# Reordering of the TensorE work for the sample-attention steps among the mixing-projection chunks

A Trainium2 kernel in raw Bass, reviewed for correctness before it was run.

## The reference

~~~python
import math, functools
import jax, jax.numpy as jnp
from jax import lax
import numpy as np
D_MODEL = 1024
BATCH = 1
SEQ = 1024
DEPTH = 1
DEC_BATCH = 8
DEC_SEQ = 4
PAST_LEN = 1024
PAGE_SIZE = 128
N_BRANCH = 4
BR_WIDTH = D_MODEL // 4
CHUNK = 128
A_GROUPS = 4
A_GDIM = BR_WIDTH // A_GROUPS
SC_WIDTH = 3
CF_WIDTH = 31
SB_HEADS = 4
SB_HDIM = BR_WIDTH // SB_HEADS
SB_BIAS_INIT = -6.0
Q_BLOCK = 128
D_FF = 2816
FFN_CONV = 3
PLE_DIM = 256
EPS = 1e-6
A_COLS = 2 * BR_WIDTH
B_COLS = 3 * BR_WIDTH
C_COLS = 2 * BR_WIDTH
D_COLS = 3 * BR_WIDTH
G_COLS = N_BRANCH * D_MODEL
IN_COLS = A_COLS + B_COLS + C_COLS + D_COLS + G_COLS
SPLITS = (A_COLS, A_COLS + B_COLS, A_COLS + B_COLS + C_COLS, A_COLS + B_COLS + C_COLS + D_COLS)
kernel_name = "hybrid_gated_branch_decoder_step"
def rmsnorm(x, g):
    xf = x.astype(jnp.float32)
    y = xf * lax.rsqrt(jnp.mean(xf * xf, axis=-1, keepdims=True) + EPS)
    return (y * g.astype(jnp.float32)).astype(x.dtype)
def layernorm(x, g, b):
    xf = x.astype(jnp.float32)
    mu = jnp.mean(xf, axis=-1, keepdims=True)
    var = jnp.mean(jnp.square(xf - mu), axis=-1, keepdims=True)
    y = (xf - mu) * lax.rsqrt(var + EPS)
    return (y * g.astype(jnp.float32) + b.astype(jnp.float32)).astype(x.dtype)
def causal_dwconv(x, w, prev):
    K = w.shape[0]
    xp = jnp.concatenate([prev.astype(x.dtype), x], axis=1)
    y = lax.conv_general_dilated(xp, w[:, None, :].astype(x.dtype), window_strides=(1,), padding='VALID',
                                 dimension_numbers=('NWC', 'WIO', 'NWC'), feature_group_count=x.shape[-1])
    return y, xp[:, xp.shape[1] - (K - 1):]
def chunk_mix(v, w_sp, b_sp, T):
    Bn, L, _ = v.shape
    vc = v.reshape(Bn, L // T, T, A_GROUPS, A_GDIM)
    w = jnp.where(jnp.tril(jnp.ones((T, T), bool)), w_sp[:, :T, :T], 0.0).astype(v.dtype)
    s = jnp.einsum('gts,bcsgd->bctgd', w, vc) + b_sp[:, :T].T[:, :, None].astype(v.dtype)
    return s.reshape(Bn, L, BR_WIDTH)
def stick_breaking(q, k, v, q_pos, bias):
    z = jnp.einsum('bqhd,bkhd->bhqk', q, k).astype(jnp.float32) * (SB_HDIM ** -0.5) \
        + bias.astype(jnp.float32)[None, :, None, None]
    k_pos = jnp.arange(k.shape[1])
    mask = k_pos[None, :] < q_pos[:, None]
    log_fail = jnp.where(mask, jax.nn.log_sigmoid(-z), 0.0)
    later = lax.cumsum(log_fail, axis=3, reverse=True) - log_fail
    a = jnp.where(mask, jnp.exp(jax.nn.log_sigmoid(z) + later), 0.0)
    return jnp.einsum('bhqk,bkhd->bqhd', a.astype(v.dtype), v)
def sb_prompt(q, k, v, bias):
    Bn, S = q.shape[:2]
    def blk(i):
        qb = lax.dynamic_slice_in_dim(q, i * Q_BLOCK, Q_BLOCK, axis=1)
        return stick_breaking(qb, k, v, i * Q_BLOCK + jnp.arange(Q_BLOCK), bias)
    o = lax.map(blk, jnp.arange(S // Q_BLOCK))
    return jnp.moveaxis(o, 0, 1).reshape(Bn, S, SB_HEADS, SB_HDIM)
def sb_sample(q, k, v, bias, cache_k, cache_v, page_table):
    Bn, T = q.shape[:2]
    past_k = cache_k[page_table].reshape(Bn, -1, SB_HEADS, SB_HDIM)
    past_v = cache_v[page_table].reshape(Bn, -1, SB_HEADS, SB_HDIM)
    past_len = past_k.shape[1]
    k_all = jnp.concatenate([past_k.astype(k.dtype), k], axis=1)
    v_all = jnp.concatenate([past_v.astype(v.dtype), v], axis=1)
    return stick_breaking(q, k_all, v_all, past_len + jnp.arange(T), bias)
def _layer(x, p, prev_b, prev_c, prev_f, attend, chunk_len,
           g_mix, w_in, ln_v_g, ln_v_b, w_sp, b_sp, conv_b_w, conv_c_w, ln_c_g, ln_c_b, sb_bias,
           w_br, w_o, g_ffn, w_up, ffn_conv_w, w_down, g_ple, w_ple_gate, w_ple):
    Bn, T, _ = x.shape
    h = rmsnorm(x, g_mix)
    a_in, b_in, c_in, d_in, gate_in = jnp.split(h @ w_in, SPLITS, axis=-1)
    u, va = jnp.split(jax.nn.gelu(a_in), 2, axis=-1)
    va = layernorm(va, ln_v_g, ln_v_b)
    out_a = u * chunk_mix(va, w_sp, b_sp, chunk_len)
    bg, cg, xb = jnp.split(b_in, 3, axis=-1)
    conv_b, new_b = causal_dwconv(cg * xb, conv_b_w, prev_b)
    out_b = bg * conv_b
    ca, cgate = jnp.split(c_in, 2, axis=-1)
    conv_c, new_c = causal_dwconv(ca * jax.nn.sigmoid(cgate), conv_c_w, prev_c)
    out_c = jax.nn.silu(layernorm(conv_c, ln_c_g, ln_c_b))
    q, k, v = [t.reshape(Bn, T, SB_HEADS, SB_HDIM) for t in jnp.split(d_in, 3, axis=-1)]
    out_d = attend(q, k, v, sb_bias).reshape(Bn, T, BR_WIDTH)
    branches = jnp.stack([out_a, out_b, out_c, out_d], axis=2)
    br = jnp.einsum('btkc,kcd->btkd', branches, w_br)
    gates = jax.nn.sigmoid(gate_in).reshape(Bn, T, N_BRANCH, D_MODEL)
    x = x + jnp.sum(gates * br, axis=2) @ w_o
    up, new_f = causal_dwconv(rmsnorm(x, g_ffn) @ w_up, ffn_conv_w, prev_f)
    ga, gb = jnp.split(up, 2, axis=-1)
    x = x + (jax.nn.silu(ga) * gb) @ w_down
    x = x + jax.nn.sigmoid(rmsnorm(x, g_ple) @ w_ple_gate) * (p @ w_ple)
    return x, k, v, va, new_b, new_c, new_f
def setup_inputs(seed: int = 0) -> dict:
    key = jax.random.key(seed)
    ks = jax.random.split(key, 40)
    n_pages = PAST_LEN // PAGE_SIZE
    n_used = DEC_BATCH * n_pages
    n_phys = n_used + n_used // 4
    def nrm(k, shape, scale=1.0):
        return scale * jax.random.normal(k, shape, jnp.float32)
    def gain(k, shape):
        return 1.0 + 0.1 * jax.random.normal(k, shape, jnp.float32)
    page_table = jax.random.permutation(ks[7], n_phys)[:n_used].reshape(DEC_BATCH, n_pages).astype(jnp.int32)
    return {
        'x_prompt': nrm(ks[0], (BATCH, SEQ, D_MODEL)),
        'x_sample': nrm(ks[1], (DEC_BATCH, DEC_SEQ, D_MODEL)),
        'p_prompt': nrm(ks[2], (DEPTH, BATCH, SEQ, PLE_DIM)),
        'p_sample': nrm(ks[3], (DEPTH, DEC_BATCH, DEC_SEQ, PLE_DIM)),
        'cache_k': nrm(ks[4], (DEPTH, n_phys, PAGE_SIZE, SB_HEADS, SB_HDIM)),
        'cache_v': nrm(ks[5], (DEPTH, n_phys, PAGE_SIZE, SB_HEADS, SB_HDIM)),
        'page_table': page_table,
        'state_conv_b': nrm(ks[8], (DEPTH, DEC_BATCH, SC_WIDTH - 1, BR_WIDTH), 0.5),
        'state_conv_c': nrm(ks[9], (DEPTH, DEC_BATCH, CF_WIDTH - 1, BR_WIDTH), 0.5),
        'state_ffn_conv': nrm(ks[10], (DEPTH, DEC_BATCH, FFN_CONV - 1, 2 * D_FF)),
        'g_mix': gain(ks[11], (DEPTH, D_MODEL)),
        'w_in': nrm(ks[12], (DEPTH, D_MODEL, IN_COLS), D_MODEL ** -0.5),
        'ln_v_g': gain(ks[13], (DEPTH, BR_WIDTH)),
        'ln_v_b': nrm(ks[14], (DEPTH, BR_WIDTH), 0.02),
        'w_sp': nrm(ks[15], (DEPTH, A_GROUPS, CHUNK, CHUNK), CHUNK ** -0.5),
        'b_sp': gain(ks[16], (DEPTH, A_GROUPS, CHUNK)),
        'conv_b_w': nrm(ks[17], (DEPTH, SC_WIDTH, BR_WIDTH), SC_WIDTH ** -0.5),
        'conv_c_w': nrm(ks[18], (DEPTH, CF_WIDTH, BR_WIDTH), CF_WIDTH ** -0.5),
        'ln_c_g': gain(ks[19], (DEPTH, BR_WIDTH)),
        'ln_c_b': nrm(ks[20], (DEPTH, BR_WIDTH), 0.02),
        'sb_bias': SB_BIAS_INIT + 0.1 * jax.random.normal(ks[31], (DEPTH, SB_HEADS), jnp.float32),
        'w_br': nrm(ks[21], (DEPTH, N_BRANCH, BR_WIDTH, D_MODEL), BR_WIDTH ** -0.5),
        'w_o': nrm(ks[22], (DEPTH, D_MODEL, D_MODEL), D_MODEL ** -0.5),
        'g_ffn': gain(ks[23], (DEPTH, D_MODEL)),
        'w_up': nrm(ks[24], (DEPTH, D_MODEL, 2 * D_FF), D_MODEL ** -0.5),
        'ffn_conv_w': nrm(ks[25], (DEPTH, FFN_CONV, 2 * D_FF), FFN_CONV ** -0.5),
        'w_down': nrm(ks[26], (DEPTH, D_FF, D_MODEL), D_FF ** -0.5),
        'g_ple': gain(ks[27], (DEPTH, D_MODEL)),
        'w_ple_gate': nrm(ks[28], (DEPTH, D_MODEL, D_MODEL), D_MODEL ** -0.5),
        'w_ple': nrm(ks[29], (DEPTH, PLE_DIM, D_MODEL), PLE_DIM ** -0.5),
        'g_final': gain(ks[30], (D_MODEL,)),
    }
def reference(x_prompt, x_sample, p_prompt, p_sample, cache_k, cache_v, page_table,
              state_conv_b, state_conv_c, state_ffn_conv,
              g_mix, w_in, ln_v_g, ln_v_b, w_sp, b_sp, conv_b_w, conv_c_w, ln_c_g, ln_c_b, sb_bias,
              w_br, w_o, g_ffn, w_up, ffn_conv_w, w_down, g_ple, w_ple_gate, w_ple, g_final):
    xp, xs = x_prompt, x_sample
    Bp, Bs, Ts = x_prompt.shape[0], x_sample.shape[0], x_sample.shape[1]
    kp, vp, cbp, ccp, cfp = [], [], [], [], []
    ks_, vs_, cvs, cbs, ccs, cfs = [], [], [], [], [], []
    for i in range(DEPTH):
        prm = (g_mix[i], w_in[i], ln_v_g[i], ln_v_b[i], w_sp[i], b_sp[i], conv_b_w[i], conv_c_w[i],
               ln_c_g[i], ln_c_b[i], sb_bias[i], w_br[i], w_o[i], g_ffn[i], w_up[i], ffn_conv_w[i], w_down[i],
               g_ple[i], w_ple_gate[i], w_ple[i])
        zb = jnp.zeros((Bp, SC_WIDTH - 1, BR_WIDTH), xp.dtype)
        zc = jnp.zeros((Bp, CF_WIDTH - 1, BR_WIDTH), xp.dtype)
        zf = jnp.zeros((Bp, FFN_CONV - 1, 2 * D_FF), xp.dtype)
        xp, k_, v_, _, nb, nc, nf = _layer(xp, p_prompt[i], zb, zc, zf, sb_prompt, CHUNK, *prm)
        kp.append(k_); vp.append(v_); cbp.append(nb); ccp.append(nc); cfp.append(nf)
        attend = functools.partial(sb_sample, cache_k=cache_k[i], cache_v=cache_v[i], page_table=page_table)
        xs, k_, v_, va, nb, nc, nf = _layer(xs, p_sample[i], state_conv_b[i], state_conv_c[i],
                                            state_ffn_conv[i], attend, Ts, *prm)
        ks_.append(k_); vs_.append(v_); cvs.append(va); cbs.append(nb); ccs.append(nc); cfs.append(nf)
    y_prompt = rmsnorm(xp, g_final)
    y_sample = rmsnorm(xs, g_final)
    return (y_prompt, y_sample,
            jnp.stack(kp), jnp.stack(vp), jnp.stack(cbp), jnp.stack(ccp), jnp.stack(cfp),
            jnp.stack(ks_), jnp.stack(vs_), jnp.stack(cvs), jnp.stack(cbs), jnp.stack(ccs), jnp.stack(cfs))
_drawn_inputs = setup_inputs
def setup_inputs(seed=0):
    import zlib
    import numpy as np
    out = dict(_drawn_inputs(seed))
    spreads = {}
    factors = {'ln_v_b': 2.929, 'ln_c_b': 8.0, 'sb_bias': 8.0, 'g_ple': 4.31}
    for name, (base, spread) in spreads.items():
        noise = np.random.default_rng([zlib.crc32(name.encode()), seed]).standard_normal(out[name].shape)
        drawn = base * np.exp(spread * noise) if base else spread * noise
        out[name] = __import__('jax').numpy.asarray(drawn.astype(out[name].dtype))
    for name, factor in factors.items():
        out[name] = (out[name] * factor).astype(out[name].dtype)
    return out
~~~

## The kernel before

This version passed the check below.

Parts that the change does not touch are left out, as marked.

~~~python
from contextlib import ExitStack
import numpy as np
import concourse.bass as bass
from concourse import mybir
F32 = mybir.dt.float32
F32R = mybir.dt.float32r
I32 = mybir.dt.int32
ALU = mybir.AluOpType
ACT = mybir.ActivationFunctionType
P = 128
D_MODEL = 1024
KT = D_MODEL // P
TP = 1024
NB, TS = 8, 4
NS = NB * TS
T = TP + NS
CH = T // 3
NCH = 3
PC = TP - 2 * CH
W = 256
HEADS, HD = 4, 64
D_FF = 2816
FT = D_FF // P
GROUPS = (5, 5, 4, 4, 4)
UPS = (6, 5, 4, 4, 3)
AHEAD = (0, 5, 4, 5, 4)
N_PAGES, PAGE = 8, 128
N_PHYS = 80
EPS = 1e-6
N_MIX = 20
N_GATE = 32
QC = 512
NEG = -1.0e30
CW = 31
LB = 2 + TP + NB * (2 + TS)
LC = (CW - 1) + TP + NB * (CW - 1 + TS)
# ... lines 37 to 44 left out
def hybrid_layer(nc, d):
    units = units_of_prompt()
    NU = len(units)
    STEPS = NU + 1 + N_PAGES
    ctx = ExitStack()
    with ctx:
        def sem(name):
            return ctx.enter_context(nc.semaphore(name))
        base = 16512
        def at(name, shape, dt, offset):
            size = int(np.prod(shape[1:])) * 4
            assert offset % 32 == 0 and base + offset + size <= 229344, (name, offset, size)
            return nc.alloc_sbuf_tensor_at(name, shape, dt, offset=base + offset)
        w_raw = at("w_raw", [P, 2, 1280], F32, 0)
# ... lines 59 to 71 left out
        X = at("X", [P, KT, T], F32, M0)
# ... lines 73 to 102 left out
        qbd = at("qbd", [P, 2, NB, 2, TS], F32, A0 + 3584)
        ptab = at("ptab", [1, NB * N_PAGES], I32, A0 + 4096)
        le_s = at("le_s", [P, 2, P], F32, Q0 + 19232)
        zb_s = at("zb_s", [P, 4, P], F32, Q0 + 20256)
# ... lines 107 to 145 left out
        ps = ctx.enter_context(nc.psum_tensor("ps", [P, 8, 512], F32))
# ... lines 147 to 168 left out
        sp_high = sem("sp_high")
        new_kept = sem("new_kept")
        z_full, z_read = sem("z_full"), sem("z_read")
        lch = sem("lch")
# ... lines 173 to 236 left out
        def d_tiles(ph):
            return sum(n for name, _, n, _ in phases[:ph] if name not in ("w_mix", "w_up"))
        UP = [3 + 2 * g for g in range(len(GROUPS))]
        DOWN = [4 + 2 * g for g in range(len(GROUPS))]
        PLE = len(phases) - 1
        DVE_LOWS = (3, 7)
# ... lines 243 to 258 left out
        def is_last(i):
            return units[i][2] == 0 if i < NU else i == STEPS - 1
        def on_diagonal(i):
            return units[i][2] * P >= units[i][1] * QC if i < NU else i == NU
        SLOTS = N_PAGES + 3
        def va_block(blk):
            return vaT[:, blk, :] if blk < 8 else vaT_new[0:NS, :]
        MM = 3 * KT
        SHARE = 4 * NCH * MM // NU
        def chunk_done_by(i):
            v, left = divmod(SHARE * i, MM)
            return (6 + (v - 1) // NCH, (v - 1) % NCH) if left == 0 and 1 <= v <= 4 * NCH else None
        def bufs(i):
            if i < NU:
# ... lines 273 to 277 left out
        def chains_before(i):
            return sum(1 for j in range(min(i, STEPS)) if is_last(j))
        def pages(engine, g, cache, ring, landed):
            page = N_PAGES - 1 - g
            for b in range(NB):
                phys = engine.value_load(ptab[0:1, b * N_PAGES + page:b * N_PAGES + page + 1],
                                         min_val=0, max_val=N_PHYS - 1)
                src = d[cache][bass.ds(phys, 1)].rearrange("a p n -> p (a n)")
# ... lines 286 to 288 left out
        def _(sp):
# ... lines 290 to 318 left out
            for n in range(8, 13):
                sp.wait_ge(w_split, n - 1)
                sp.dma_start(w_raw[:, n % 2, 0:1024], d["w_mix"][n]).then_inc(w_in[n % 2], 16)
            sp.wait_ge(new_kept, 1)
            for name, dst in (("lnv", lnv), ("wsp", wsp), ("bsp", bsp), ("bss", bss), ("wss", wss)):
                sp.dma_start(dst[:], d[name]).then_inc(mixc_in, 16)
# ... lines 325 to 328 left out
            tile_at = {0: 13, 2: 14, 3: 15, 5: 16, 6: 17, 8: 18, 9: 19}
            for s in range(SLOTS):
                if s in tile_at:
                    n = tile_at[s]
                    sp.wait_ge(w_split, n - 1)
                    sp.dma_start(w_raw[:, n % 2, 0:1024], d["w_mix"][n]).then_inc(w_in[n % 2], 16)
                if 2 <= s + 1 < N_PAGES:
                    sp.wait_ge(z_full, NU + s + 1)
                    keys_of(s + 1)
# ... lines 338 to 361 left out
        def _(pool):
# ... lines 363 to 379 left out
            def split(ph, p0=0, p1=None, norm=None):
# ... lines 381 to 383 left out
                if p0 == 0:
                    for j in range(2):
# ... lines 386 to 388 left out
                        one(0, j)
                        if norm is not None:
                            for c in ((0, 1), (2,))[j]:
                                lows(norm, c)
# ... lines 393 to 400 left out
            for i in range(-1, NU + 2):
                j = i + 1
                if j < NU:
                    w = width(j)
                    pool.wait_ge(sp_high, j + 1)
                    pool.tensor_tensor(spl_lo[:, j % 3, w], spl[:, j % 3, w], spl_hi[:, j % 3, w],
                                       ALU.subtract).then_inc(sp_ready, 1)
                if chunk_done_by(i) is not None and chunk_done_by(i)[1] == NCH - 1:
                    n = chunk_done_by(i)[0] + 2
                    pool.wait_ge(a_full, 3 * (n - 1))
# ... lines 411 to 422 left out
        def _(pe):
# ... lines 424 to 440 left out
            def a_tile(p, j, b, a, norm=None):
                for c in range(NCH):
                    if norm == 0 and c < 2:
                        for c1 in ((0, 1), (2,))[c]:
                            norm_sum(0, c1)
                    if c == 0:
                        pe.wait_ge(w_split, p * 2 + (b + j + 1))
                    if norm is not None:
                        for t in (6, 7):
                            pe.wait_ge(*lows_done(KT * (NCH * norm + c) + t))
# ... lines 451 to 460 left out
                            pe.wait_ge(w_split, n + 1)
                        pe.wait_ge(a_read, 3 * n + c - 2)
                    blk, kind = divmod(m, 3)
                    w_ = (w_lo if kind == 2 else w_hi)[:, n % 2, blk * P:(blk + 1) * P]
                    r_ = (h_lo if kind == 1 else h_hi)[:, blk, tokens(c)]
                    mm = pe.matmul(ps[:, c, 0:CH], w_, r_, start=(m == 0), stop=(m == MM - 1))
                    if m == MM - 1:
                        mm.then_inc(a_full, 1)
            def d_tile(j, dn, blocks, rhs_hi, rhs_lo, norm=None, first=None):
                for c in range(NCH):
                    if not (isinstance(dn, int) and dn == 0):
                        pe.wait_ge(d_read, dn * 3 + (c - 2))
                    if first is not None:
                        first(c)
                    product(j, blocks, lambda i: rhs_hi(i, c), lambda i: rhs_lo(i, c),
                            ps[:, 3 + c, 0:CH], d_full)
                    if norm is not None and c >= 1:
                        norm_sum(norm, c - 1)
                if norm is not None:
                    norm_sum(norm, NCH - 1)
            def transpose(src, n, bank):
                blk = n % 9
                w_ = P if blk < 8 else NS
                if n >= 2:
                    pe.wait_ge(tr_read, n - 1)
                for t in range(2):
                    mm = pe.transpose(ps[0:w_, bank, t * P:(t + 1) * P],
                                      src[:, t, blk * P:blk * P + w_], ident[:])
                mm.then_inc(tr_full, 1)
            pe.wait_ge(consts_in, 16 * 6)
            for n in range(6):
                a_tile(n // 2, n % 2, 0, n, norm=0 if n == 0 else None)
            pe.wait_ge(a_read, 18)
            for n in range(9):
                transpose(v, n, 6 + n % 2)
            pe.wait_ge(att_in, 16 * 6)
            pe.wait_ge(tr_read, 9)
            pe.wait_ge(qk_ready, 2)
            def scores(i):
                if i >= NU:
                    pe.wait_ge(z_read, i)
                elif i >= 2:
                    pe.wait_ge(z_read, i - 1)
                bank = z_bank(i)
                if i < NU:
                    h, qc, kb = units[i]
                    r = slice(HD * (h % 2), HD * (h % 2) + HD)
                    kc = slice(kb * P, (kb + 1) * P)
                    qs = slice(qc * QC + offset(i), (qc + 1) * QC)
                    mm = pe.matmul(ps[:, bank, width(i)], k[r, h // 2, kc], q[r, h // 2, qs],
                                   start=True, stop=True)
                elif i == NU:
                    pe.wait_ge(qk_ready, 2)
                    for hp in range(2):
                        mm = pe.matmul(ps[0:NS, bank, hp * 64:(hp + 1) * 64], k[:, hp, TP:T],
                                       qbd[:, hp].rearrange("p b h t -> p (b h t)"),
                                       start=True, stop=True)
                mm.then_inc(z_full, 1)
            def page_scores(i, piece):
                g = i - NU - 1
                hp, b = divmod(piece, NB)
                if piece == 0:
                    pe.wait_ge(z_read, i)
                    pe.wait_ge(kp_in[g % 2], 16 * NB * (g // 2 + 1))
                col = hp * 64 + b * 8
                mm = pe.matmul(ps[:, z_bank(i), col:col + 8],
                               k_pages[:, g % 2, b, hp * PAGE:(hp + 1) * PAGE],
                               qbd[:, hp, b].rearrange("p h t -> p (h t)"), start=True, stop=True)
                if piece == 2 * NB - 1:
                    mm.then_inc(z_full, 1)
            def chain_bank(i):
                return 3 + units[i][0] % 2 if i < NU else 3
            def later(i):
                pe.wait_ge(sp_ready, i + 1)
                n = keys(i)
                if i < NU:
                    out = ps[:, chain_bank(i), width(i)]
                    pe.matmul(out, tri_r[:], spl_hi[:, i % 3, width(i)], start=is_first(i),
                              stop=False, skip_group_check=True)
                    pe.matmul(out, tri_r[:], spl_lo[:, i % 3, width(i)], start=False,
                              stop=is_last(i), skip_group_check=True).then_inc(later_full, 1)
                    return
                pe.matmul(ps[:, chain_bank(i), width(i)], tri[0:n, :], bufs(i)[2][0:n, width(i)],
                          start=is_first(i), stop=is_last(i), skip_group_check=True
                          ).then_inc(later_full, 1)
            def rest(i):
                pe.wait_ge(t_ready, i + 1)
                if i < NU and not is_last(i):
                    for part in (spl_hi, spl_lo):
                        pe.matmul(ps[:, chain_bank(i), width(i)], comp_r[:],
                                  part[:, i % 3, width(i)], start=False, stop=False,
                                  skip_group_check=True)
                elif not is_last(i):
                    n = keys(i)
                    pe.matmul(ps[:, chain_bank(i), width(i)], comp[0:n, :],
                              bufs(i)[2][0:n, width(i)], start=False, stop=False,
                              skip_group_check=True)
            def values(i):
                pe.wait_ge(a_ready, i + 1)
                if is_first(i) and chains_before(i):
                    pe.wait_ge(o_read, chains_before(i))
                if i < NU:
                    h, qc, kb = units[i]
                    r = HD * (h % 2)
                    mm = pe.matmul(ps[r:r + HD, 7, width(i)], vT[:, kb, h * HD:(h + 1) * HD],
                                   av[:, i % 3, width(i)], start=is_first(i), stop=is_last(i),
                                   skip_group_check=True)
                elif i == NU:
                    for hp in range(2):
                        mm = pe.matmul(ps[:, 7, hp * 64:(hp + 1) * 64],
                                       vT_new[0:NS, hp * P:(hp + 1) * P],
                                       bufs(i)[3][0:NS, hp * 64:(hp + 1) * 64],
                                       start=(hp == 0), stop=False, skip_group_check=True)
                mm.then_inc(pv_done, 1)
            def page_values(i, piece):
                g = i - NU - 1
                hp, b = divmod(piece, NB)
                if piece == 0:
                    pe.wait_ge(a_ready, i + 1)
                    pe.wait_ge(vp_in, 16 * NB * (g + 1))
                col = hp * 64 + b * 8
                mm = pe.matmul(ps[:, 7, col:col + 8], v_pages[:, b, hp * P:(hp + 1) * P],
                               bufs(i)[3][:, col:col + 8], start=False, stop=is_last(i),
                               skip_group_check=True)
                if piece == 2 * NB - 1:
                    mm.then_inc(pv_done, 1)
            for i in range(-3, NU + 4):
                third = SHARE // 3
                if i + 3 < NU:
                    scores(i + 3)
                if 0 <= i < NU:
                    mix_part(SHARE * i, SHARE * i + third)
                    later(i)
                    mix_part(SHARE * i + third, SHARE * i + 2 * third)
                if i >= 4:
                    values(i - 4)
                if 1 <= i <= NU:
                    rest(i - 1)
                if 0 <= i < NU:
                    mix_part(SHARE * i + 2 * third, SHARE * (i + 1))
            def spatial(m):
                if m == 0:
                    pe.wait_ge(va_done, 9)
                    pe.wait_ge(tables_masked, 2)
                if m >= 2:
                    pe.wait_ge(mix_read, m - 1)
                if m < 4:
                    t, half = m // 2, m % 2
                    for c4 in range(4):
                        for g in range(2):
                            f = (2 * t + g) * 64
                            mm = pe.matmul(ps[64 * g:64 * g + 64, 4 + 2 * half,
                                              c4 * P:(c4 + 1) * P],
                                           vaT[:, 4 * half + c4, f:f + 64], wsp[:, 2 * t + g, :],
                                           start=True, stop=True)
                else:
                    for t in range(2):
                        for g in range(2):
                            f = (2 * t + g) * 64
                            mm = pe.matmul(ps[64 * g:64 * g + 64, 4, t * NS:(t + 1) * NS],
                                           vaT_new[0:NS, f:f + 64], wss[:, 2 * t + g, :],
                                           start=True, stop=True)
                mm.then_inc(mix_full, 1)
            for x in range(8 * NCH):
                s, second = divmod(x, 2)
                if not second and s < SLOTS:
                    if s == 0:
                        scores(NU)
                    elif s <= N_PAGES:
                        for m in range(2 * NB):
                            page_scores(NU + s, m)
                    if 2 <= s:
                        rest(NU + s - 2)
                    if 1 <= s <= N_PAGES + 1:
                        later(NU + s - 1)
                    if s == 2:
                        pe.wait_ge(new_kept, 1)
                        values(NU)
                    elif s > 2:
                        for m in range(2 * NB):
                            page_values(NU + s - 2, m)
                mix_part((4 * NCH + x) * MM, (4 * NCH + x + 1) * MM)
                if 1 <= x < 10:
                    if x == 1:
                        pe.wait_ge(va_act, 1)
                    transpose(va, x + 8, 4 + 2 * (x % 2))
                if 14 <= x < 19:
                    spatial(x - 14)
            for n in range(18, 20):
                a_tile(n // 2, n % 2, 0, n)
            pe.wait_ge(o_read, chains_before(STEPS))
            pe.wait_ge(z_read, STEPS)
            def norm_of_c(m):
                if m >= 2 * NCH:
                    return
                c = m // 2
                if m % 2 == 0:
                    pe.wait_ge(c_conv, 2)
                    for t in range(2):
                        mm = pe.matmul(ps[:, 6, 0:CH], mean256[:], cv[:, t, tokens(c)],
                                       start=(t == 0), stop=(t == 1))
                    mm.then_inc(c_mean, 1)
                else:
                    pe.wait_ge(c_sq, c + 1)
                    for t in range(2):
                        mm = pe.matmul(ps[:, 7, 0:CH], mean256[:], csq[:, t, :],
                                       start=(t == 0), stop=(t == 1))
                    mm.then_inc(c_var, 1)
            for br in range(4):
                s = br % 2
                pe.wait_ge(slot_ready, br + 1)
                def gate_and_branch(p, after=None):
                    for j in range(2):
                        a_tile(p, j, first_tile[1] + 8 * br, p * 2 + (N_MIX + 8 * br + j))
                        d_tile(j, p * 2 + (8 * br + j), (8, 9),
                               lambda i, c: slot_hi[:, s, i, tokens(c)],
                               lambda i, c: slot_lo[:, s, i, tokens(c)])
                        if after is not None:
                            after(p * 2 + j)
                if br == 2:
                    for p in range(KT // 2):
                        gate_and_branch(p, norm_of_c)
                    continue
                if br == 0:
                    pe.wait_ge(mix_read, 5)
                    gate_and_branch(0)
                with pe.Fori(1 if br == 0 else 0, KT // 2) as p:
                    gate_and_branch(p)
            def o_tile(p, j, norm=None, first=None):
                pe.wait_ge(w_split, p * 2 + (first_tile[2] + j + 1))
                d_tile(j, p * 2 + (d_tiles(2) + j), range(8),
                       lambda i, c: h_hi[:, i, tokens(c)], lambda i, c: h_lo[:, i, tokens(c)],
                       norm, first)
            o_tile(0, 0, first=lambda c: pe.wait_ge(m_ready, c + 1))
            o_tile(0, 1)
            with pe.Fori(1, KT // 2 - 1) as p:
                o_tile(p, 0)
                o_tile(p, 1)
            o_tile(KT // 2 - 1, 0)
            o_tile(KT // 2 - 1, 1, norm=1)
            for g, size in enumerate(GROUPS):
                if g == 0:
                    a_tile(0, 0, first_tile[UP[0]], normed_tiles(UP[0]), norm=1)
                    a_tile(0, 1, first_tile[UP[0]], normed_tiles(UP[0]) + 1)
                with pe.Fori(1 if g == 0 else 0, UPS[g]) as f:
                    for j in range(2):
                        a_tile(f, j, first_tile[UP[g]], f * 2 + (normed_tiles(UP[g]) + j))
                last = g == len(GROUPS) - 1
                where = hidden_slots(g)
                def down_tile(p, j, norm=None):
                    pe.wait_ge(w_split, p * 2 + (first_tile[DOWN[g]] + j + 1))
                    d_tile(j, p * 2 + (d_tiles(DOWN[g]) + j), range(size),
                           lambda i, c: hid_hi[:, where[i], tokens(c)],
                           lambda i, c: hid_lo[:, where[i], tokens(c)], norm)
                if last:
                    dn = d_tiles(DOWN[g])
                    pe.wait_ge(w_split, first_tile[DOWN[g]] + 1)
                    pe.wait_ge(hid_ready, FT - 1)
                    for half in range(2):
                        if half:
                            pe.wait_ge(hid_ready, FT)
                        for c in range(NCH):
                            if not half:
                                pe.wait_ge(d_read, dn * 3 + (c - 2))
                            for i in (range(size - 1, size) if half else range(size - 1)):
                                wh, wl = (w_[:, 0, i * P:(i + 1) * P] for w_ in (w_hi, w_lo))
                                hh, hl = (b[:, where[i], tokens(c)] for b in (hid_hi, hid_lo))
                                for n, (w_, r_) in enumerate(((wh, hh), (wh, hl), (wl, hh))):
                                    mm = pe.matmul(ps[:, 3 + c, 0:CH], w_, r_,
                                                   start=(i == 0 and n == 0),
                                                   stop=(half == 1 and n == 2))
                            if half:
                                mm.then_inc(d_full, 1)
                else:
                    pe.wait_ge(hid_ready, sum(GROUPS[:g + 1]))
                    down_tile(0, 0)
                down_tile(0, 1)
                with pe.Fori(1, KT // 2 - 1) as p:
                    down_tile(p, 0)
                    down_tile(p, 1)
                down_tile(KT // 2 - 1, 0)
                down_tile(KT // 2 - 1, 1, norm=2 if last else None)
            def embedding_tile(p, j, norm=None):
                a_tile(p, j, first_tile[PLE], p * 2 + (normed_tiles(PLE) + j), norm)
                if norm is not None:
                    pe.wait_ge(p_ready, 2)
                d_tile(j, p * 2 + (d_tiles(PLE) + j), (8, 9),
                       lambda i, c: p_hi[i][:, tokens(c)], lambda i, c: p_lo[i][:, tokens(c)])
            embedding_tile(0, 0, norm=2)
            embedding_tile(0, 1)
            with pe.Fori(1, KT // 2) as p:
                embedding_tile(p, 0)
                embedding_tile(p, 1)
            for c in range(NCH):
                norm_sum(3, c)
        @block.scalar
        def _(act):
            def square(n, i, c, x):
                act.wait_ge(n_add, i + (27 * n + 1))
                act.activation(norm_bufs[n][0][:, c, :], x, ACT.Square).then_inc(n_sq, 1)
            def squares_of_tile(n, p, j, done, count, chunks=range(NCH)):
                for c in chunks:
                    act.wait_ge(done, p * 6 + (count + 3 * j + c + 1))
                    square(n, p * 6 + (3 * j + c), c,
                           X[:, bass.ds(p * 2 + j, 1), tokens(c)].rearrange("p a n -> p (a n)"))
            def root(n, c):
                m = NCH * n + c
                act.wait_ge(n_sum, m + 1)
                act.activation(norm_bufs[n][2][:, c, :], ps[:, 6 + m % 2, 0:CH], ACT.Sqrt,
                               bias=eps_col).then_inc(n_std, 1)
            def highs(n, c):
                for t in range(KT):
                    act.wait_ge(n_t, 8 * (NCH * n + c) + t + 1)
                    act.activation(h_hi[:, t, tokens(c)], norm_bufs[n][3][:, t % 4, :], ACT.Copy
                                   ).then_inc(n_hi, 1)
            def squares_and_norm(n, ph):
                count = 3 * d_tiles(ph)
                with act.Fori(0, KT // 2 - 1) as p:
                    for j in range(2):
                        squares_of_tile(n, p, j, d_read, count)
                p = KT // 2 - 1
                act.preload_act_table_set("sqrt_and_others")
                squares_of_tile(n, p, 0, d_read, count)
                squares_of_tile(n, p, 1, d_read, count, (0, 1))
                root(n, 0)
                highs(n, 0)
                squares_of_tile(n, p, 1, d_read, count, (2,))
                for c in (1, 2):
                    root(n, c)
                    highs(n, c)
            def evacuate_chunk(a, c, dst, func=ACT.Copy):
                act.wait_ge(a_full, a * 3 + (c + 1))
                act.activation(dst[:, tokens(c)], ps[:, c, 0:CH], func).then_inc(a_read, 1)
            def evacuate(a, dst, func=ACT.Copy, after=lambda c: None):
                for c in range(NCH):
                    evacuate_chunk(a, c, dst, func)
                    after(c)
            def evacuate_padded(a, dst, pad, after=lambda c: None):
                for c in range(NCH):
                    act.wait_ge(a_full, a * 3 + (c + 1))
                    if c < NCH - 1:
                        act.activation(dst[:, pad + c * CH:pad + (c + 1) * CH], ps[:, c, 0:CH],
                                       ACT.Copy).then_inc(a_read, 1)
                    else:
                        act.activation(dst[:, pad + c * CH:pad + TP], ps[:, c, 0:PC], ACT.Copy)
                        act.activation(sample_cols(dst, pad), as_samples(ps[:, c, PC:CH]),
                                       ACT.Copy).then_inc(a_read, 1)
                    after(c)
# ... lines 809 to 847 left out
            for i in range(-2, NU + 2):
                if i >= 2:
                    weights_of(i - 2)
                if i + 2 < NU:
                    softplus_part(i + 2)
                if chunk_done_by(i) is not None:
                    n, c = chunk_done_by(i)
                    evacuate_chunk(n, c, (va if n < 8 else u)[:, n % 2, :])
# ... lines 856 to 858 left out
            def turn(n, c):
                s, second = divmod(3 * (n - 10) + c, 2)
                if not second and s <= N_PAGES:
                    act.preload_act_table_set("natural_log_exp_and_others")
                    softplus_part(NU + s)
                if second and 1 <= s <= N_PAGES + 1:
                    act.preload_act_table_set("natural_log_exp_and_others")
                    weights_of(NU + s - 1)
                if second and 1 <= s - 2 < N_PAGES:
                    act.wait_ge(pv_done, NU + s - 1)
                    pages(act, s - 2, "cache_v", v_pages, vp_in)
# ... lines 870 to 897 left out
            def gates(p, j, a, used, gate=gate):
                for c in range(NCH):
                    act.wait_ge(a_full, p * 6 + ((a + j) * 3 + c + 1))
                    if not (isinstance(p, int) and p == 0 and used + j == 0):
                        act.wait_ge(g_used, p * 6 + ((used + j) * 3 + c - 2))
                    act.activation(gate[:, c, :], ps[:, c, 0:CH], ACT.Sigmoid).then_inc(a_read, 1)
            act.wait_ge(out_va, 16)
            for br in range(4):
                if br == 2:
                    for m in range(KT):
                        gates(m // 2, m % 2, N_MIX + 16, 16)
                        c = m // 2
                        if c < NCH and m % 2 == 0:
                            act.wait_ge(c_cent, c + 1)
                            act.activation(csq[:], cv[:, :, tokens(c)], ACT.Square
                                           ).then_inc(c_sq, 1)
                        elif c < NCH:
                            act.wait_ge(c_var, c + 1)
                            if c:
                                act.wait_ge(c_norm, c)
                            act.activation(cstd[:], ps[:, 7, 0:CH], ACT.Sqrt, bias=eps_col
                                           ).then_inc(c_std, 1)
                        elif m == 2 * NCH:
                            act.wait_ge(c_norm, NCH)
                            for t in range(2):
# ... lines 923 to 979 left out
        def _(dve):
# ... lines 981 to 1006 left out
            def scale(n, c, gains, last=False):
# ... lines 1008 to 1015 left out
                for t in range(KT):
                    i = KT * m + t
                    if not last and t - 2 in DVE_LOWS:
                        low(t - 2)
                    if not last and i >= 4:
                        dve.wait_ge(*lows_done(i - 4))
                    x = X[:, t, tokens(c)]
                    dve.scalar_tensor_tensor(out=x if last else norm_bufs[n][3][:, t % 4, :],
                                             in0=x, scalar=gains[:, t:t + 1], in1=rstd,
                                             op0=ALU.mult, op1=ALU.mult).then_inc(n_t, 1)
                if not last:
                    low(KT - 1)
            def add_tiles(n, ph, gains, base=X):
# ... lines 1029 to 1035 left out
                def tile(p, j):
                    for c in range(NCH):
                        add(p, j, c)
                    if n is not None:
                        for c in range(NCH):
                            add_square(n, p * 6 + (3 * j + c), c, c)
                with dve.Fori(0, KT // 2 - (n is not None)) as p:
                    tile(p, 0)
                    tile(p, 1)
# ... lines 1045 to 1085 left out
            def biased(i):
                w, n = width(i), keys(i)
                dve.wait_ge(z_full, i + 1)
                if 5 <= i < NU:
                    dve.wait_ge(a_ready, i - 4)
                elif i >= NU:
                    dve.wait_ge(a_ready, i - 3)
                src, out = ps[0:n, z_bank(i), w], bufs(i)[0][0:n, w]
# ... lines 1094 to 1112 left out
            def softplus(i):
                w, n = width(i), keys(i)
                dve.wait_ge(l_ready, i + 1)
                if i >= NU:
                    dve.wait_ge(z_full, i + 1)
                elif i + 2 < NU:
                    dve.wait_ge(z_full, i + 3)
                else:
# ... lines 1121 to 1148 left out
            for i in range(-2, NU + 5):
# ... lines 1150 to 1153 left out
                if 0 <= i + 1 < NU:
                    softplus(i + 1)
                if i >= 5 and is_last(i - 5):
                    output(i - 5)
            dve.wait_ge(o_read, chains_before(NU))
# ... lines 1159 to 1176 left out
            def mixed(m):
# ... lines 1178 to 1188 left out
                else:
# ... lines 1190 to 1193 left out
                    link(dve.tensor_tensor(u[:, :, TP:T], u[:, :, TP:T], va[:, :, TP:T], ALU.mult))
            dve.tensor_copy(vT_new[0:NS, :], vT[0:NS, 8, :]).then_inc(new_kept, 1)
            dve.wait_ge(new_kept, 1)
            for t in range(2):
                dve.memset(pb[:, t, 0:2], 0.0).then_inc(pads_ready, 1)
                dve.memset(pcv[:, t, 0:CW - 1], 0.0).then_inc(pads_ready, 1)
            for x in range(3 * 8):
                s, second = divmod(x, 2)
                if not second and s <= N_PAGES:
                    biased(NU + s)
                    softplus(NU + s)
                if second:
                    if 1 <= s <= N_PAGES + 1:
                        exponent(NU + s - 1)
                    if s == N_PAGES + 2:
                        output(STEPS - 1)
                        dve.wait_ge(o_read, chains_before(STEPS))
                        into_slot(0, q[:])
                        into_slot(1, u[:])
# ... lines 1213 to 1293 left out
            for br in range(4):
                a, dn = N_MIX + 8 * br, 8 * br
                if br < 2:
                    for m in range(KT):
                        merge(m // 2, m % 2, a, dn, br == 0)
                        steps[8 * br + m]()
                elif br == 2:
                    for m in range(KT):
                        merge(m // 2, m % 2, a, dn, False)
                        c = m // 2
                        if c < NCH and m % 2 == 0:
                            dve.wait_ge(c_mean, c + 1)
                            for t in range(2):
# ... lines 1307 to 1309 left out
                            dve.wait_ge(c_cent, c + 1)
                        elif c < NCH:
                            dve.wait_ge(c_std, c + 1)
                            link(dve.reciprocal(cstd[:], cstd[:]))
# ... lines 1314 to 1317 left out
                            dve.wait_ge(c_norm, c + 1)
                        elif m == 2 * NCH:
                            dve.wait_ge(c_act, 2)
                            into_slot(1, cv[:])
# ... lines 1322 to 1369 left out
            for g in range(len(GROUPS)):
                last = g == len(GROUPS) - 1
                own_tiles = sum(GROUPS[:g + 1]) - f0
                with Loop(0, own_tiles, 4) as f:
                    hidden(f, g, f0, f)
                if not last:
                    hidden(own_tiles, g, f0, AHEAD[g + 1])
                f0 += UPS[g]
# ... lines 1378 to 1399 left out
def layout(i):
# ... lines 1401 to 1435 left out
    k_, q_ = np.arange(P)[:, None], np.arange(P)[None, :]
    later = (q_ > k_).astype(f)
    causal = np.stack([later, np.where(q_ > k_, 0, NEG).astype(f)], axis=1)
    col = np.arange(P)
    cb, ct = (col // 8) % NB, col % TS
# ... lines 1441 to 1468 left out
OUTS = dict(y=(KT, P, T), k_out=(P, 2, T), v_out=(P, 2, T), va_out=(NS, W), b_last=(2, P, NB + 1, 2),
            c_last=(2, P, NB + 1, CW - 1), ffn_last=(P, 2 * FT, 2 * (NB + 1)))
def kernel(**inputs):
# ... lines 1472 to 1475 left out
    d = {n: nc.dram_tensor(n + "_dram", a.shape, mybir.dt.from_np(a.dtype), kind="ExternalInput").ap()
         for n, a in arrays.items()}
    for n, shape in OUTS.items():
        d[n] = nc.dram_tensor(n + "_dram", shape, F32, kind="ExternalOutput").ap()
# ... lines 1480 to 1496 left out
~~~

## The change

The tail of sample attention runs as nine steps threaded through the 24 chunks of the mixing projection. The change spreads each step's TensorE work over both chunks of a slot. Scores go ahead of the even chunk, the carry and running-sum products ahead of the odd chunk, and the value products behind the odd chunk. TensorE should then find the results from VectorE and ScalarE already there instead of waiting at the head of every even chunk.

~~~diff
--- before.py
+++ after.py
@@ -622,25 +622,26 @@
                                            start=True, stop=True)
                 mm.then_inc(mix_full, 1)
             for x in range(8 * NCH):
                 s, second = divmod(x, 2)
-                if not second and s < SLOTS:
-                    if s == 0:
-                        scores(NU)
-                    elif s <= N_PAGES:
-                        for m in range(2 * NB):
-                            page_scores(NU + s, m)
-                    if 2 <= s:
-                        rest(NU + s - 2)
-                    if 1 <= s <= N_PAGES + 1:
-                        later(NU + s - 1)
-                    if s == 2:
-                        pe.wait_ge(new_kept, 1)
-                        values(NU)
-                    elif s > 2:
-                        for m in range(2 * NB):
-                            page_values(NU + s - 2, m)
+                step = NU + s - 2 if second else NU + s
+                pieces = 1 <= step - NU <= N_PAGES
+                if second and NU <= step < STEPS:
+                    rest(step)
+                if second and 1 <= s <= N_PAGES + 1:
+                    later(NU + s - 1)
+                if step == NU and not second:
+                    scores(NU)
+                if pieces and not second:
+                    for m in range(2 * NB):
+                        page_scores(step, m)
                 mix_part((4 * NCH + x) * MM, (4 * NCH + x + 1) * MM)
+                if step == NU and second:
+                    pe.wait_ge(new_kept, 1)
+                    values(NU)
+                if pieces and second:
+                    for m in range(2 * NB):
+                        page_values(step, m)
                 if 1 <= x < 10:
                     if x == 1:
                         pe.wait_ge(va_act, 1)
                     transpose(va, x + 8, 4 + 2 * (x % 2))
~~~

## The check

The check is the build for the chip, then a run in the instruction-level simulator with its race detector on. The run must end, and the outputs must be finite and agree with the reference within bounds. The ways it can end:

A. it passes
B. a data race: two accesses to the same memory (SBUF, PSUM or DRAM) that nothing orders, a PSUM bank conflict among them
C. a semaphore race: a wait that different increments can meet, or an increment or clear that is not ordered with a wait and can change what the wait sees
D. deadlock or hang: instructions wait on each other for ever, whether the build finds the cycle, the simulator stops, or the run times out
E. NaN or inf turns up in an output or on the way
F. wrong values: finite, but they differ from the reference by more than the check allows
G. a read of memory that was never written or still holds another tile's data, or an access out of bounds
H. the build refuses the kernel: no space, an operand or instruction that the hardware rules do not allow, or a check of the builder such as low-precision accumulation
I. the chip stops the program with an error

## The review, before the run

Notation: slot `s` covers chunks x = 2s and 2s+1. S, R, L, V and M stand for scores, `rest`, `later`, values and `mix_part`. Step numbers are relative to NU.

**Coverage.** `N_PAGES` is 8, `STEPS` is NU+9, and x runs 0..23.
- Even x: `scores(NU)` at s=0 and `page_scores` at s=1..8. For s=9..11 `pieces` is false.
- Odd x: `rest(step)` at s=2..10 gives steps 0..8. `later(NU + s - 1)` at s=1..9 gives 0..8. `values(NU)` comes at s=2 and `page_values` at s=3..10 (1..8).
- At s=0 and 1, `step` is NU-2 and NU-1. At x=23 it is STEPS. All three are excluded from `rest` and from values.

Each call still occurs once, in rising order, so the totals of `z_full`, `later_full` and `pv_done` are unchanged.

**Accumulation.** Bank 3 needs L(i), the VectorE read, R(i), then L(i+1). In each odd chunk R(s-2) precedes L(s-1), and `rest` still waits on `t_ready`. Bank 7 keeps values in order, and `values(NU)` keeps its `o_read` wait. The visible neighbours use other banks: M 0..2, transposes and spatial products 4 and 6. `z_bank` is not shown, but each score write keeps its `z_read` wait.

**Deadlock.**
- R(s-2) at 2s+1 needs `exponent` from VectorE's trip 2s-1. That depended on L(s-2) at PE chunk 2s-1.
- L(s-1) needs `softplus` from VectorE's trip 2s-2.
- V(s-2) needs `weights_of` from ScalarE's turn 2s-1.
- VectorE's trip 2s+1 now waits for L(s-1), which PE issues before M(2s+1). ScalarE's turn 2s+1 runs after that chunk's evacuation.
- In that turn ScalarE waits `pv_done >= NU+s-1`, met by V(s-2) right after M(2s+1). V(s-2) uses page s-3, whose load ScalarE issued at turn 2s-1. The wait therefore looks backwards.
- M(x) needs the evacuation of chunk x-3, which precedes turn x-3.
- At the end, V(8) at x=21 needs page 7 from turn 19 and `weights_of(NU+8)` from turn 19. VectorE's `output(STEPS-1)` at x=21 then follows. No cycle was found.

**Buffer reuse.** This is the doubtful part, because PE order is also used as a guard.
- `page_scores(NU+s)` used to follow R(s-3), L(s-2) and V(s-3) from chunk 2s-2. It now follows the same three from chunk 2s-1. Every guard resting on `z_full` keeps its strength, including `softplus`'s `dve.wait_ge(z_full, i + 1)`.
- That guard proves R(i-3) finished, which suits a ring of three for `bufs(i)[2]`. The prompt path visibly has that depth (`i % 3`).
- One implied order is lost. M(2s) used to follow R(s-2), so `l_ready`, through ScalarE's evacuation, also implied R(i-2). A ring of two for the sample softplus would have been safe before and would race now. The sample `bufs` lines are not shown, so this place deserves the least trust. The explicit wait would be too weak for a ring of two, which argues for three.
- For the weights buffer, `weights_of(NU+s-1)` follows `later_full` of L(s-1), which follows V(s-3). Two buffers suffice even without the `pv_done` wait that the prompt path's ring of three seems to require.
- `zb_s` has four slots, guarded by `a_ready, i - 3`, independent of PE order.
- `k_pages` alternates under `z_full`. `v_pages` is single but guarded by `pv_done`.

**Other points found safe.**
- `vT_new` is still read only after the `new_kept` wait.
- Transposes and spatial products share no bank with R, L or V, and their waits are unchanged.
- After the loop, `o_read` and `z_read` still close banks 3..7. The `rest(STEPS-1)` wait closes VectorE's last read of bank 3.
- Operands, shapes and arithmetic are untouched, so numerics are the same. No new instruction form reaches the build.

Chances: A 81, B 10, C 1, D 4, E 0.5, F 2, G 1, H 0.4, I 0.1.

Forecast: A

## The result

The version passed the check.

## Why

The move keeps every step, keeps the order inside each accumulation, and leaves each visible wait met by work that comes earlier. Below, steps are relative to NU and `s` covers chunks x = 2s and 2s+1.

**Each call occurs once.** `page_scores` runs at even x for s = 1 to 8. `rest` runs at odd x for s = 2 to 10, which is steps 0 to 8. `later` runs at odd x for s = 1 to 9, and `page_values` at odd x for s = 3 to 10. At x = 23, `step` equals `STEPS`, and `if second and NU <= step < STEPS:` skips it. Without that upper bound `rest(STEPS)` would wait for `t_ready` to reach STEPS + 1. With one increment per step that value never arrives, and TensorE would hang.

**Bank 3.** The running sum needs `later(i)`, the VectorE read, `rest(i)`, then `later(i+1)`. In an odd chunk `rest(step)` for step s-2 stands above `later(NU + s - 1)`, and `rest` opens with `pe.wait_ge(t_ready, i + 1)`. Swapping the two calls would publish step s-1 without the complement of step s-2. `rest` could then also write the bank while VectorE reads it. That would give wrong values or a race.

**Softplus buffer.** `softplus(i)` waits on `dve.wait_ge(z_full, i + 1)` for the sample steps. For i of 1 to 8 that increment sits on the last matmul of `page_scores(i)` in chunk 2i. From i = 3, `rest(i-3)` stands in chunk 2(i-1)+1 = 2i-1, and for i = 1 and 2 it stands in the prompt loop, so it comes first on TensorE. The page "TensorE: Matmul & The Clock Gate" of the Trainium skill says that matmuls complete in program order. The increment therefore proves that the reads of step i-3 are over, which protects a ring of three.

The old order also proved more through `l_ready`: mixing chunk 2s followed `rest(s-2)`. That extra order is gone. A ring of two relying on it would now race. The race detector reported nothing, so either the ring is deeper or a line left out supplies another order.

**Weights and value pages.** `weights_of(NU + s - 1)` needs `later(s-1)` from chunk 2s+1, which follows the values of step s-3 in chunk 2s-1. On that reading, with the bodies of `exponent` and `weights_of` left out, two weight buffers are enough. The single `v_pages` is refilled only after `act.wait_ge(pv_done, NU + s - 1)`, which means that the values of step s-2 are done. Those use page s-3, whose load, for s of 4 and up, ScalarE issued in the turn for chunk 2s-1; the load of page 0 is in a part left out. They also need `a_ready` from the turn for chunk 2s-1.

**No cycle.** In chunk 2s+1 TensorE issues `rest`, `later`, the mixing part and the values, in that order. `rest(s-2)` needs VectorE's trip 2s-1, and `later(s-1)` needs its trip 2s-2. The mixing part needs an evacuation three chunks back. ScalarE's turn 2s+1 can wait on the values of that chunk because TensorE needs nothing from that turn to issue them. At the end, `output(STEPS - 1)` in VectorE's trip x = 21 waits for step 8's values. TensorE issues those in chunk 21 from results of trip 19 and turn 19.

**Not settled.** The depths returned by `bufs` for sample steps, `z_bank`, and the bodies of `exponent` and `weights_of` are left out. No variant with a part removed is shown, so the slips above are not run. Whether the new order is faster is also not run.

## On a chip

The pass says nothing about speed on a chip: nothing shown measures whether TensorE waits less. The reuse argument rests on matmuls completing in program order, which the same TensorE page of the Trainium skill reports from traces. No chip run of this kernel is shown.

## The review in hindsight

The forecast was right. The deciding step was the one under "Buffer reuse": it asked what each `z_full` increment proves after the move. It found that `page_scores(NU+s)` still follows `rest`, `later` and the values of steps s-3, s-2 and s-3. It then named an order that was lost, "M(2s) used to follow R(s-2)", and argued from `z_full, i + 1` and the prompt path's `i % 3` that a ring of three does not need it. The deadlock list traced the waits it names to an earlier trip or turn, or to work that TensorE issues in the same chunk without needing the trip or turn that waits.

Three sentences are loose. "One implied order is lost" counts too few, since M(2s) also used to follow L(s-1) and V(s-2). The load of page 0, which V(1) uses, is not issued by the branch of `turn` that is shown. "At s=0 and 1, `step` is NU-2 and NU-1" holds only for the odd chunks. In the even chunks of those slots `step` is NU and NU+1, and there the scores must run. The conclusion is unaffected.

## What to carry to other kernels

When work moves within one engine's in-order stream, write down for each semaphore what its increment proved before and what it proves now. Orders that were only implied, through another engine's evacuation for instance, can disappear without any wait being edited. Check them against the depth of each reused buffer, then check the index at the first and last trips and the order inside each PSUM accumulation.
